# A change to a kernel

A Trainium2 kernel in Tile for eight cores. Each change is traced through the code before it is run; then its result is given, and at the end why.

## The inputs

From the reference program:

~~~python
D_MODEL = 1024
BATCH = 1
SEQ = 1024
DEPTH = 1
HEAD_DIM = 64
NSA_HEADS = 8
NSA_KV_HEADS = 2
SWA_HEADS = 8
SWA_KV_HEADS = 2
CMP_BLOCK = 32
CMP_STRIDE = 16
CMP_HIDDEN = 256
SLC_BLOCK = 64
N_SELECT = 16
NSA_WINDOW = 512
SWA_WINDOW = 128
Q_BLOCK = 128
RMS_EPS = 1e-6
NEG = -1e30
BIG = 1e30
NSA_WIDTH = NSA_HEADS * HEAD_DIM
SWA_WIDTH = SWA_HEADS * HEAD_DIM
KV_NSA = NSA_KV_HEADS * HEAD_DIM
KV_SWA = SWA_KV_HEADS * HEAD_DIM
SPLIT_SIZES = (NSA_WIDTH, 2 * KV_NSA, 2 * KV_NSA, 2 * KV_NSA, 3 * NSA_HEADS, NSA_WIDTH,
               SWA_WIDTH, 2 * KV_SWA, SWA_WIDTH, 2 * D_MODEL)
D_IN = sum(SPLIT_SIZES)
kernel_name = 'hybrid_nsa_swa_sink_gated_block'
_drawn_inputs = setup_float32
def setup_float32(seed: int = 0) -> dict:
    key = jax.random.key(0)
    ks = jax.random.split(key, 20)
    D, L, dh = D_MODEL, DEPTH, HEAD_DIM
    nrm = lambda k, shape, fan: jax.random.normal(k, shape, jnp.float32) * (fan ** -0.5)
    return {
        'x': jax.random.normal(ks[0], (BATCH, SEQ, D), jnp.float32),
        'c': jax.random.normal(ks[1], (BATCH, D), jnp.float32),
        'w_ada': nrm(ks[2], (L, D, 3 * D), D) * 0.5,
        'b_ada': 0.01 * jax.random.normal(ks[3], (L, 3 * D), jnp.float32),
        'g_pre': 1.0 + 0.05 * jax.random.normal(ks[4], (L, D), jnp.float32),
        'g_post': 1.0 + 0.05 * jax.random.normal(ks[5], (L, D), jnp.float32),
        'w_in': nrm(ks[6], (L, D, D_IN), D),
        'pe_cmp_k': 0.02 * jax.random.normal(ks[7], (L, CMP_BLOCK, dh), jnp.float32),
        'pe_cmp_v': 0.02 * jax.random.normal(ks[8], (L, CMP_BLOCK, dh), jnp.float32),
        'w_cmp_k1': nrm(ks[9], (L, CMP_BLOCK * dh, CMP_HIDDEN), CMP_BLOCK * dh),
        'w_cmp_k2': nrm(ks[10], (L, CMP_HIDDEN, dh), CMP_HIDDEN),
        'w_cmp_v1': nrm(ks[11], (L, CMP_BLOCK * dh, CMP_HIDDEN), CMP_BLOCK * dh),
        'w_cmp_v2': nrm(ks[12], (L, CMP_HIDDEN, dh), CMP_HIDDEN),
        'w_o_nsa': nrm(ks[13], (L, NSA_WIDTH, D), NSA_WIDTH),
        'w_o_swa': nrm(ks[14], (L, SWA_WIDTH, D), SWA_WIDTH),
        'w_out': nrm(ks[15], (L, D, D), D),
        'sinks': jax.random.normal(ks[16], (L, SWA_HEADS), jnp.float32),
    }
def setup_float32(seed=0):
    import zlib
    import numpy as np
    out = dict(_drawn_inputs(seed))
    spreads = {}
    factors = {'b_ada': 4.259, 'pe_cmp_k': 64.0, 'pe_cmp_v': 8.0}
    for name, (base, spread) in spreads.items():
        noise = np.random.default_rng([zlib.crc32(name.encode()), seed]).standard_normal(out[name].shape)
        drawn = base * np.exp(spread * noise) if base else spread * noise
        out[name] = __import__('jax').numpy.asarray(drawn.astype(out[name].dtype))
    for name, factor in factors.items():
        out[name] = (out[name] * factor).astype(out[name].dtype)
    return out
def setup_inputs():
    return {k: jnp.asarray(v).astype(jnp.bfloat16) for k, v in setup_float32(0).items()}
~~~

## The kernel

This version passes the check below.

~~~python
import functools
import ml_dtypes
import numpy as np
import concourse.bass as bass
from concourse import mybir
from concourse.kernels.custom_comms.operand import DstId
from concourse.libnrt import get_dma_mask_from_physical, logical_to_physical_core_id
BF = mybir.dt.bfloat16
F32 = mybir.dt.float32
ACT = mybir.ActivationFunctionType
ALU = mybir.AluOpType
AX = mybir.AxisListType
N = 8
S = 1024
D = 1024
P = 128
DH = 64
NCB = 63
NEG = -1e30
EPS = 1e-6
KA = 100
SINK = 64
def input_shard_spec():
    ax = ("core_a", "core_b", "hbm")
    return {
        "x": (None, "hbm", None),
        "w_cmp_k1": (None, None, ("core_b", "hbm")),
        "w_cmp_v1": (None, None, ("core_b", "hbm")),
    }
def _const_tables():
    i = np.arange(P)
    ident = np.eye(P)
    q, k = i[:, None], i[None, :]
    diag_s = np.where(k > q, NEG, 0.0)
    far_s = np.where(k <= q, NEG, 0.0)
    qpos = np.arange(S)
    end = 16 * np.arange(NCB) + 31
    cm = np.where(qpos[:, None] >= end[None, :], 0.0, NEG)
    cm_s = cm.reshape(8, P, NCB).transpose(1, 0, 2).reshape(P, 8 * NCB)
    ones = np.ones((P, P))
    run = np.concatenate([far_s, np.zeros((P, 3 * P)), diag_s], 1)
    c1 = np.concatenate([ident, 32.0 * ident, ones, run, far_s, diag_s, cm_s], 1)
    cm_t = np.full((P, S), NEG)
    cm_t[:NCB] = cm.T
    cm_t[SINK] = 0.0
    return c1.astype(ml_dtypes.bfloat16), cm_t.astype(ml_dtypes.bfloat16)
def _aug_tables():
    t = np.zeros((8, 5, KA - 64, S), np.float64)
    j = np.arange(S)
    end = 16 * np.arange(64) + 31
    for h in range(8):
        sl = 2.0 ** (-(h + 1))
        t[h, 0, 32] = 1.0
        t[h, 0, 33] = 1.0
        t[h, 0, 34] = -sl * (j // 128) * 128
        t[h, 0, 35] = -sl * (j % 128)
        for kind, row in ((1, 0), (2, 1), (3, 3)):
            t[h, kind, row] = 1.0
            t[h, kind, 32] = sl * (j // 128) * 128
            t[h, kind, 33] = sl * (j % 128)
            t[h, kind, 34] = 1.0
            t[h, kind, 35] = 1.0
        t[h, 4, 2, :64] = 1.0
        t[h, 4, 32, :64] = sl * (end // 128) * 128
        t[h, 4, 33, :64] = sl * (end % 128)
        t[h, 4, 34, :64] = 1.0
        t[h, 4, 35, :64] = 1.0
        t[h, 4, 3, SINK] = 1.0
    return t.astype(ml_dtypes.bfloat16)
@functools.cache
def _phys(node, logical):
    return logical_to_physical_core_id(logical, node, trn_type="TRN2")
def _chip(arm):
    r = arm.logical % N
    base = arm.logical - r
    return r, [_phys(arm.node_id_4, base + t) for t in range(N)], int(arm) % 128
def _masks(me, cores, per):
    order = sorted(range(len(cores)), key=lambda t: bin(get_dma_mask_from_physical(me, cores[t])).count("1"))
    taken, out = 0, [0] * len(cores)
    for t in order:
        free = get_dma_mask_from_physical(me, cores[t]) & ~taken
        mine = [e for e in range(16) if free >> e & 1][:per]
        assert len(mine) == per
        out[t] = sum(1 << e for e in mine)
        taken |= out[t]
    return out
def kernel(tc, ins, outs):
    nc = tc.nc
    out = outs[0]
    w_in = ins["w_in"]
    c1_np, cmt_np = _const_tables()
    c1_d = nc.inline_tensor(c1_np, name="tab_c1")
    cmt_d = nc.inline_tensor(cmt_np, name="tab_cmt")
    aug_d = nc.inline_tensor(_aug_tables(), name="tab_aug")
    ET = mybir.EngineType
    with tc.sbuf_pool(name="sb", bufs=1) as sb, tc.sbuf_pool(name="wk", bufs=2) as wk, tc.psum_pool(
        name="ps", bufs=6
    ) as psA, tc.psum_pool(name="pso", bufs=2) as psO:
        def T(name, shape, dt=BF):
            return sb.tile(shape, dt, name=name)
        def bank():
            return psA.tile([P, 512], F32, name="bank", tag="bank")
        def tileO():
            return psO.tile([P, 512], F32, name="op", tag="op")
        xn_mine = T("xn_mine", [P, 4, 8, P])
        xn_all = T("xn_all", [P, 8, 8, P])
        mod_mine = T("mod_mine", [P, 2], F32)
        mod_all = T("mod_all", [P, 8, 2], F32)
        gate_mine = T("gate_mine", [P, 1], F32)
        gate_all = T("gate_all", [P, 8, 1], F32)
        kraw = T("kraw", [P, S])
        ka = {b: T("ka_" + b, [P, S]) for b in ("s", "w", "b")}
        va = {b: T("va_" + b, [P, 8, 65]) for b in ("s", "w", "b")}
        gi_mine = T("gi_mine", [P, 8, 4], F32)
        gi = T("gi", [P, 8, 4], F32)
        hid_mine = T("hid_mine", [P, 64])
        hid = T("hid", [P, 2, 128])
        rec_a = T("rec_a", [P, 2, 4, 64])
        rec_b = T("rec_b", [P, 2, 4, 64])
        rec_o = T("rec_o", [P, 2, 8, 512])
        shared = [xn_all[:], mod_all[:], gate_all[:], gi[:], kraw[:], hid[:], rec_a[:], rec_b[:], rec_o[:]]
        shared += [ka[b][0:64, :] for b in ka] + [va[b][:] for b in va]
        def row_of(r, ph):
            return (r % 2) * 512 + ph * 256 + (r // 2) * 64
        with tc.collective(replica_groups=[list(range(N))], shared_outs=shared, sems=14) as cc, tc.manual_schedule(
            engines={ET.SP, ET.PE}
        ):
            e0, e1, eg, e2, e5, _ = cc.sems[:6]
            e3 = [cc.sems[5], cc.sems[12]]
            loc4 = cc.sems[13]
            e4 = cc.sems[6:10]
            loc = cc.sems[10]
            eb = cc.sems[11]
            def transfer(arm, phys, mask, sem, pieces):
                to = DstId(rid=arm.pa.rid, pnc=phys % N)
                return bass.RemoteDMATransfer(
                    dma_engine_mask=mask,
                    pieces=[
                        ([src], [bass.Dst(dst, rid=to.rid, pnc=to.pnc, write_sem=sem.sem)]) for src, dst in pieces
                    ],
                )
            def exchange(build, local=None):
                for arm in tc.SwitchCoreId([ET.Pool], n=512):
                    r, cores, me = _chip(arm)
                    tr = build(arm, r, cores, me)
                    if tr:
                        cc.remote_dma_fused(tr, local_sem=local)
            x_h = T("x_h", [P, 4, D])
            xv = ins["x"][0].rearrange("(t p) d -> p t d", p=P)
            cT = T("cT", [P, 8])
            bT = T("bT", [P, 3])
            gpre = T("gpre", [P, 8])
            epsd = T("epsd", [P, 2], F32)
            nc.vector.memset(epsd[:, 0:1], EPS * D)
            nc.vector.memset(epsd[:, 1:2], EPS)
            warm = T("warm", [P, 1], F32)
            c1 = T("c1", list(c1_np.shape))
            w_ada = T("w_ada", [P, 8, 384])
            wav = ins["w_ada"][0].rearrange("(k p) c -> p k c", p=P)
            nc.sync.dma_start(out=x_h[:, 0:1, :], in_=xv[:, 0:1, :])
            nc.scalar.dma_start(out=c1[:, 0:384], in_=c1_d[:, 0:384])
            nc.scalar.dma_start(out=cT[:], in_=ins["c"][0].rearrange("(k p) -> p k", p=P))
            nc.scalar.activation(out=warm[:], in_=epsd[:, 0:1], func=ACT.Sqrt)
            nc.sync.dma_start(out=x_h[:, 1:2, :], in_=xv[:, 1:2, :])
            nc.sync.dma_start(out=x_h[:, 2:4, :], in_=xv[:, 2:4, :])
            pid = nc.sync.partition_id()
            nc.sync.dma_start(out=w_ada[:, :, 0:256], in_=wav[:, :, bass.ds(pid * 256, 256)])
            nc.sync.dma_start(out=bT[:, 0:2], in_=ins["b_ada"][0, bass.ds(pid * 256, 256)].rearrange("(j p) -> p j", p=P))
            ident = c1[:, 0:128]
            ident32 = c1[:, 128:256]
            ones = c1[:, 256:384]
            run_s = c1[:, 384:1024]
            pair_s = c1[:, 1024:1280]
            cm_s = c1[:, 1280 : 1280 + 8 * NCB]
            w_sb = T("w_sb", [P, 8, 384])
            ws = T("ws", [P, 8, 384])
            wv = w_in[0].rearrange("(k p) c -> p k c", p=P)
            def wload(c0, n, col):
                nc.sync.dma_start(out=w_sb[:, :, c0 : c0 + n], in_=wv[:, :, bass.ds(col, n)])
            br = pid % 4
            gr = pid // 4
            kcol = 512 + br * 256 + (br // 3) * 1048 + gr * 64
            wload(0, 64, kcol)
            wload(64, 64, kcol + 128)
            nc.sync.dma_start(out=gpre[:], in_=ins["g_pre"][0].rearrange("(k p) -> p k", p=P))
            vsend = T("vsend", [P, 8, 65])
            vc = T("vc", [P, 130])
            negw = T("negw", [P, 8, 68])
            kc = T("kc", [P, P])
            pm = T("pm", [P, 8, 4, 4], F32)
            nc.gpsimd.memset(vsend[:], 1.0)
            nc.gpsimd.memset(negw[:], 0.0)
            nc.gpsimd.memset(vc[:], 0.0)
            nc.gpsimd.memset(vc[0:NCB, 64:65], 1.0)
            nc.gpsimd.memset(vc[SINK : SINK + 1, 129:130], 1.0)
            nc.gpsimd.memset(kc[0:64, :], 0.0)
            nc.gpsimd.memset(hid_mine[:], 0.0)
            nc.gpsimd.memset(gi_mine[:], 2.0)
            nc.gpsimd.memset(pm[:], 1e29)
            nc.gpsimd.memset(pm[:, :, 2, 0], 0.0)
            def norm(i):
                xt = x_h[:, i, :]
                ss = wk.tile([P, 1], F32, name="ss", bufs=4)
                if i % 2 == 0:
                    junk = wk.tile([P, D], BF, name="junk", bufs=1)
                    nc.scalar.activation(out=junk[:], in_=xt, func=ACT.Square, accum_out=ss[:])
                else:
                    junk2 = wk.tile([P, D], BF, name="junk2", bufs=1)
                    nc.vector.scalar_tensor_tensor(
                        out=junk2[:], in0=xt, scalar=1.0, in1=xt, op0=ALU.mult, op1=ALU.mult, accum_out=ss[:]
                    )
                rs = wk.tile([P, 1], F32, name="rs", bufs=4)
                nc.scalar.activation(out=rs[:], in_=ss[:], func=ACT.Sqrt, bias=epsd[:, 0:1])
                nc.vector.reciprocal(out=rs[:], in_=rs[:])
                dg = wk.tile([P, P], BF, name="dg", bufs=4)
                nc.vector.tensor_scalar(out=dg[:], in0=ident32, scalar1=rs[:], scalar2=None, op0=ALU.mult)
                for h in range(2):
                    tp = bank()
                    for k in range(4):
                        kk = 4 * h + k
                        nc.tensor.matmul(tp[:, k * P : (k + 1) * P], lhsT=x_h[:, i, kk * P : (kk + 1) * P], rhs=dg[:], start=True, stop=True)
                    dst = xn_mine[:, i, 4 * h : 4 * h + 4, :].rearrange("p k r -> p (k r)")
                    if h:
                        nc.scalar.copy(out=dst, in_=tp[:])
                    else:
                        nc.vector.tensor_copy(out=dst, in_=tp[:])
                def send_xn(arm, r, cores, me):
                    pair = [cores[r], cores[r ^ 1]]
                    m = _masks(me, pair, 8)
                    src = xn_mine[:, i].rearrange("p k s -> p (k s)")
                    dst = xn_all[:, (r % 2) * 4 + i].rearrange("p k s -> p (k s)")
                    return [transfer(arm, pair[t], m[t], e0, [(src, dst)]) for t in range(2)]
                exchange(send_xn, loc)
            wm0 = T("wm0", [P, 512])
            nc.vector.memset(wm0[:], 0.0)
            idle = bank()
            for _ in range(10):
                nc.tensor.matmul(idle[:], lhsT=wm0[:, 0:P], rhs=wm0[:], start=True, stop=True)
            norm(0)
            norm(1)
            mps = bank()
            for j in range(2):
                for k in range(8):
                    nc.tensor.matmul(
                        mps[:, j : j + 1], lhsT=w_ada[:, k, j * P : (j + 1) * P], rhs=cT[:, k : k + 1], start=k == 0, stop=k == 7
                    )
            nc.vector.tensor_tensor(out=mod_mine[:], in0=mps[:, 0:2], in1=bT[:, 0:2], op=ALU.add)
            def send_mod(arm, r, cores, me):
                m = _masks(me, cores, 2)
                return [transfer(arm, cores[t], m[t], e1, [(mod_mine[:], mod_all[:, r, :])]) for t in range(N)]
            exchange(send_mod, loc)
            norm(2)
            norm(3)
            idle = bank()
            for _ in range(5):
                nc.tensor.matmul(idle[:], lhsT=ident, rhs=x_h[:, 0, 0:512], start=True, stop=True)
            nc.scalar.activation(out=warm[:], in_=xn_mine[:, 3, 7, 0:1], func=ACT.Tanh)
            nc.vector.tensor_copy(out=w_sb[:, 0, 128:130], in_=xn_mine[:, 3, 3, 126:128])
            nc.scalar.copy(out=w_sb[:, 0, 130:132], in_=xn_mine[:, 3, 7, 126:128])
            wload(128, 64, pid * 64)
            wload(192, 64, pid * 64 + 1816)
            wg = T("wg", [P, 8, 24])
            nc.sync.dma_start(out=wg[:], in_=wv[:, :, 1280:1304])
            pe = T("pe", [32, 128])
            nc.sync.dma_start(out=pe[:, 0:64], in_=ins["pe_cmp_k"][0])
            nc.sync.dma_start(out=pe[:, 64:128], in_=ins["pe_cmp_v"][0])
            w1 = T("w1", [P, 32, 64])
            for kv, name in enumerate(("w_cmp_k1", "w_cmp_v1")):
                nc.sync.dma_start(
                    out=w1[64 * kv : 64 * kv + 64], in_=ins[name][0].rearrange("(t d) c -> d t c", t=32)
                )
            cc.wait_inc(e1, 16, acquire=[mod_all[:]])
            mod = mod_all[:].rearrange("p r j -> p (r j)")
            amul = T("amul", [P, 8], F32)
            nc.vector.scalar_tensor_tensor(out=amul[:], in0=mod[:, 8:16], scalar=1.0, in1=gpre[:], op0=ALU.add, op1=ALU.mult)
            hT = T("hT", [P, 8, P])
            pid_p = nc.gpsimd.partition_id()
            xn_halves = xn_mine[:].rearrange("p (f t) k (h r) -> p f t k h r", f=2, h=2)
            for k in range(8):
                nc.gpsimd.tensor_scalar(
                    out=hT[:, k, :].rearrange("p (f r) -> p f r", f=2),
                    in0=xn_halves[:, :, bass.ds(pid_p // 4, 1), k, bass.ds((pid_p // 2) % 2, 1), :].rearrange(
                        "p f o q r -> p (f o q) r"
                    ),
                    scalar1=amul[:, k : k + 1],
                    scalar2=mod[:, k : k + 1],
                    op0=ALU.mult,
                    op1=ALU.add,
                )
            shf = T("shf", [P, 8])
            nc.vector.tensor_copy(out=shf[:], in_=mod[:, 0:8])
            for k in range(8):
                nc.vector.tensor_scalar(
                    out=ws[:, k, 0:128], in0=w_sb[:, k, 0:128], scalar1=amul[:, k : k + 1], scalar2=None, op0=ALU.mult
                )
            pid_v = nc.vector.partition_id()
            bps = tileO()
            bc = T("bc", [P, 8], F32)
            def bias(j):
                for k in range(8):
                    nc.tensor.matmul(
                        bps[:, j : j + 1], lhsT=w_sb[:, k, j * P : (j + 1) * P], rhs=shf[:, k : k + 1], start=k == 0, stop=k == 7
                    )
            bias(0)
            idle = bank()
            for _ in range(5):
                nc.tensor.matmul(idle[:], lhsT=ident, rhs=x_h[:, 0, 0:512], start=True, stop=True)
            nc.vector.tensor_copy(out=bc[:, 0:1], in_=bps[:, 0:1])
            for k in range(8):
                nc.scalar.mul(out=ws[:, k, 128:256], in_=w_sb[:, k, 128:256], mul=amul[:, k : k + 1])
            cc.wait_inc(e0, 64, acquire=[xn_all[:]])
            def proj(j, h, between=None):
                ps = bank()
                for k in range(8):
                    if k == 4 and between:
                        between()
                    nc.tensor.matmul(
                        ps[:], lhsT=ws[:, k, j * P : (j + 1) * P], rhs=xn_all[:, 4 * h : 4 * h + 4, k, :], start=k == 0, stop=k == 7
                    )
                return ps
            kvT = T("kvT", [P, S])
            def values_of(h):
                vps = psO.tile([P, 4, 64], BF, name="vps", tag="op")
                for t in range(4):
                    nc.tensor.transpose(vps[:, t, :], kvT[64:128, (4 * h + t) * P : (4 * h + t + 1) * P], c1[64:128, 64:128])
                nc.vector.tensor_copy(out=vsend[:, 4 * h : 4 * h + 4, 0:64], in_=vps[:])
                def send_kv(arm, r, cores, me):
                    mates = cores[r - r % 4 : r - r % 4 + 4]
                    m = _masks(me, mates, 4)
                    b = r % 4
                    hs = slice(h * 512, (h + 1) * 512)
                    if b == 0:
                        pieces = [(kvT[:, hs], kraw[:, hs])]
                    else:
                        n = "swb"[b - 1]
                        vs = slice(4 * h, 4 * h + 4)
                        pieces = [
                            (kvT[0:64, hs], ka[n][0:64, hs]),
                            (vsend[:, vs].rearrange("p t c -> p (t c)"), va[n][:, vs].rearrange("p t c -> p (t c)")),
                        ]
                    return [transfer(arm, mates[t], m[t], e2, pieces) for t in range(4)]
                exchange(send_kv, loc)
            def kv_out(h, ps):
                m = h * 512 + (256 if h else 512)
                nc.vector.tensor_scalar(
                    out=kvT[:, h * 512 : m], in0=ps[:, 0 : m - h * 512], scalar1=bc[:, 0:1], scalar2=None, op0=ALU.add
                )
                if h:
                    nc.scalar.activation(out=kvT[:, m : m + 256], in_=ps[:, 256:512], func=ACT.Identity, bias=bc[:, 0:1])
            kv_out(0, proj(0, 0))
            kv_out(1, proj(0, 1, lambda: values_of(0)))
            bias(1)
            nc.vector.tensor_scalar(out=bc[:, 3:4], in0=bps[:, 1:2], scalar1=0.125, scalar2=None, op0=ALU.mult)
            peT = T("peT", [P, 32])
            hps = bank()
            hb = T("hb", [P, 2], F32)
            def hidden(col, n, rhs):
                for t in range(32):
                    for kv in range(2):
                        pr = slice(64 * kv, 64 * kv + 64)
                        nc.tensor.matmul(hps[pr, col : col + n], lhsT=w1[pr, t, :], rhs=rhs(pr, t), start=t == 0, stop=t == 31)
            def positions():
                pps = psO.tile([P, 32], BF, name="pps", tag="op")
                nc.tensor.transpose(pps[:], pe[:], c1[0:32, 0:32])
                nc.vector.tensor_copy(out=peT[:], in_=pps[:])
                hidden(64, 1, lambda pr, t: peT[pr, t : t + 1])
                nc.vector.tensor_copy(out=hb[:, 0:1], in_=hps[:, 64:65])
                nc.vector.tensor_scalar(out=hb[:, 1:2], in0=hps[:, 64:65], scalar1=0.5, scalar2=None, op0=ALU.mult)
            q2 = T("q2", [P, 2, S])
            qa, qb = q2[:, 0, :], q2[:, 1, :]
            for h in range(2):
                hs = slice(h * 512, (h + 1) * 512)
                ps = proj(1, h, None if h else lambda: values_of(1))
                if h == 0:
                    positions()
                nc.vector.tensor_scalar(
                    out=qa[0:64, hs], in0=ps[0:64, :], scalar1=0.125, scalar2=bc[0:64, 3:4], op0=ALU.mult, op1=ALU.add
                )
                nc.scalar.activation(out=qb[0:64, hs], in_=ps[64:128, :], func=ACT.Identity, scale=0.125, bias=bc[64:128, 3:4])
            zs = T("zs", [P, S])
            def z_half(h, between=None):
                ps = proj(2, h, between)
                thz = wk.tile([P, 512], BF, name="thz", bufs=1)
                zl = wk.tile([P, 512], BF, name="zl", bufs=1)
                def finish():
                    nc.scalar.activation(out=thz[:], in_=ps[:], func=ACT.Tanh, scale=0.5, bias=bc[:, 4:5])
                    nc.scalar.activation(out=zl[:], in_=ps[:], func=ACT.Identity, bias=bc[:, 2:3])
                    nc.vector.scalar_tensor_tensor(
                        out=zs[:, h * 512 : (h + 1) * 512], in0=thz[:], scalar=1.0, in1=zl[:], op0=ALU.add, op1=ALU.mult
                    )
                return finish
            wb = {"s": (ka["s"], va["s"], qa), "w": (ka["w"], va["w"], qa), "b": (ka["b"], va["b"], qb)}
            def blocks(b, i):
                lo = {"s": 0, "w": max(0, i - 4), "b": max(0, i - 1)}[b]
                far = {"s": -1, "w": i - 4, "b": i - 1}[b]
                return [(j, "diag" if j == i else "far" if j == far else "") for j in range(lo, i + 1)]
            def row_max_unit(i, unit):
                qs = slice(i * P, (i + 1) * P)
                ps = bank()
                segs = []
                for u, (b, j, m, part) in enumerate(unit):
                    if segs and segs[-1][0] == b:
                        segs[-1][2] += 1
                        segs[-1][4].append(m)
                    else:
                        segs.append([b, u, 1, j, [m], part])
                for b, u0, n, j0, ms, part in segs:
                    kt, _, qt = wb[b]
                    c = slice(u0 * P, (u0 + n) * P)
                    nc.tensor.matmul(ps[:, c], lhsT=qt[0:KA, qs], rhs=kt[0:KA, j0 * P : (j0 + n) * P], start=True, stop=True)
                for b, u0, n, j0, ms, part in segs:
                    c = slice(u0 * P, (u0 + n) * P)
                    res = pm[:, i, "swcb".index(b), part : part + 1]
                    if any(ms):
                        m0 = (j0 - i + 1 if b == "b" else j0 - i + 4) * P
                        nc.vector.tensor_tensor_reduce(
                            out=rmj[:, 0 : n * P],
                            in0=ps[:, c],
                            in1=(pair_s if b == "b" else run_s)[:, m0 : m0 + n * P],
                            scale=-1.0,
                            scalar=1e29,
                            op0=ALU.add,
                            op1=ALU.min,
                            accum_out=res,
                        )
                    else:
                        nc.vector.tensor_reduce(out=res, in_=ps[:, c], axis=AX.X, op=ALU.max, negate=True)
            rmj = T("rmj", [P, 512])
            def row_max_units(i):
                blk = [("b", j, m, 0) for j, m in blocks("b", i)]
                for b in "ws":
                    bl = blocks(b, i)
                    if b == "s" and len(blk) % 4 and len(bl) > 4 - len(blk) % 4 and len(bl) <= 4:
                        blk += [None] * (4 - len(blk) % 4)
                    base = len(blk)
                    parts = [(base + u) // 4 for u in range(len(bl))]
                    for u, (j, m) in enumerate(bl):
                        blk.append((b, j, m, parts[u] - parts[0]))
                res = []
                for u in range(0, len(blk), 4):
                    res.append([x for x in blk[u : u + 4] if x])
                return res
            def put_max(i):
                nc.vector.tensor_reduce(out=negw[:, i, 64:68], in_=pm[:, i], axis=AX.X, op=ALU.min)
                ps = bank()
                nc.tensor.matmul(ps[0:68, 0:128], lhsT=negw[:, i, :], rhs=ident, start=True, stop=True)
                nc.scalar.copy(out=q2[64:68, :, i * P : (i + 1) * P], in_=ps[64:68, 0:128].unsqueeze(1).to_broadcast([4, 2, P]))
            def scores(unit):
                ps = bank()
                for u, (i, b, j, m, _, _) in enumerate(unit):
                    qs = slice(i * P, (i + 1) * P)
                    c = slice(u * P, (u + 1) * P)
                    if b == "c":
                        nc.tensor.matmul(ps[:, c], lhsT=ident, rhs=cmt[:, qs], start=True, stop=False)
                        nc.tensor.matmul(ps[:, c], lhsT=kc[0:KA, :], rhs=qa[0:KA, qs], start=False, stop=True)
                    else:
                        kt, _, qt = wb[b]
                        nc.tensor.matmul(ps[:, c], lhsT=kt[0:KA, j * P : (j + 1) * P], rhs=qt[0:KA, qs], start=True, stop=True)
                w = len(unit) * P
                pt = wk.tile([P, 512], BF, name="pt", bufs=6)
                nc.scalar.activation(out=pt[:, :w], in_=ps[:, :w], func=ACT.Exp)
                for u, (i, b, j, m, _, _) in enumerate(unit):
                    c = slice(u * P, (u + 1) * P)
                    if m == "diag":
                        nc.gpsimd.affine_select(
                            out=pt[:, c], in_=pt[:, c], pattern=[[1, P]], base=0, channel_multiplier=-1, compare_op=ALU.is_ge, fill=0.0
                        )
                    elif m == "far":
                        nc.gpsimd.affine_select(
                            out=pt[:, c], in_=pt[:, c], pattern=[[-1, P]], base=-1, channel_multiplier=1, compare_op=ALU.is_ge, fill=0.0
                        )
                return pt
            ops = {}
            ons = {}
            def values(unit, pt):
                for u, (i, b, j, m, first, last) in enumerate(unit):
                    if i not in ops:
                        ops[i] = tileO()
                    op = ops[i]
                    lhsT = pt[:, u * P : (u + 1) * P]
                    if b == "c":
                        nc.tensor.matmul(op[:, 65:130], lhsT=lhsT, rhs=vc[:, 65:130], start=False, stop=True)
                        nc.tensor.matmul(op[:, 0:65], lhsT=lhsT, rhs=vc[:, 0:65], start=True, stop=True)
                        finish_a(i)
                    else:
                        o0 = {"b": 65, "w": 130, "s": 195}[b]
                        nc.tensor.matmul(
                            op[:, o0 : o0 + 65], lhsT=lhsT, rhs=wb[b][1][:, j, :], start=first, stop=last and b != "b"
                        )
            def finish_a(i):
                o4 = ops[i][:, 0:260].rearrange("p (b c) -> p b c", c=65)
                sm = wk.tile([P, 4], F32, name="sm")
                nc.vector.scalar_tensor_tensor(
                    out=sm[:], in0=o4[:, :, 64], scalar=1e-30, in1=gi[:, i, :], op0=ALU.max, op1=ALU.mult
                )
                rc = wk.tile([P, 4], F32, name="rc")
                nc.vector.reciprocal(out=rc[:], in_=sm[:])
                on = ons[i] = wk.tile([P, 4, 64], BF, name="on")
                nc.vector.tensor_tensor(
                    out=on[:], in0=o4[:, :, 0:64], in1=rc[:].unsqueeze(2).to_broadcast([P, 4, 64]), op=ALU.mult
                )
            ogT = T("ogT", [P, S])
            def finish_b(i):
                qs = slice(i * P, (i + 1) * P)
                on = ons.pop(i)
                ops.pop(i)
                tp = bank()[:, 0:128]
                nc.tensor.matmul(tp[64:128, :], lhsT=on[:, 1, :], rhs=ident, start=True, stop=True)
                for n, b in enumerate((0, 2, 3)):
                    nc.tensor.matmul(tp[0:64, :], lhsT=on[:, b, :], rhs=ident, start=n == 0, stop=n == 2)
                nc.vector.tensor_tensor(out=ogT[:, qs], in0=tp, in1=zs[:, qs], op=ALU.mult)
            def merge(g):
                ps = bank()
                for c in range(4):
                    for k in range(8):
                        nc.tensor.matmul(
                            ps[:, c * P : (c + 1) * P],
                            lhsT=wm[:, k, (4 * g + c) * P : (4 * g + c + 1) * P],
                            rhs=hT[:, k, :],
                            start=k == 0,
                            stop=k == 7,
                        )
                nc.scalar.activation(out=mt_all[:, g].rearrange("p c r -> p (c r)"), in_=ps[:], func=ACT.Tanh, scale=0.5)
            mt_all = T("mt_all", [P, 4, 4, P])
            def gate_row():
                cc.wait_inc(eg, 16, acquire=[gate_all[:]])
                gp = T("gp", [P, 8])
                nc.vector.tensor_tensor(out=gp[:], in0=gate_all[:].rearrange("p r j -> p (r j)"), in1=gpost[:], op=ALU.mult)
                ps = bank()
                for k in range(4):
                    for h in range(2):
                        nc.tensor.matmul(
                            ps[64 * h : 64 * h + 64, k * P : (k + 1) * P],
                            lhsT=gp[:, 4 * h + k : 4 * h + k + 1].to_broadcast([P, 64]),
                            rhs=ident,
                            start=True,
                            stop=True,
                        )
                nc.scalar.copy(out=grow[:], in_=ps[:])
            def row_max(i):
                for u in row_max_units(i):
                    row_max_unit(i, u)
            gpost = T("gpost", [P, 8])
            def aug(dst, kind, n):
                nc.sync.dma_start(out=dst, in_=aug_d[bass.ds(pid, 1), kind, :, :n].rearrange("o r c -> (o r) c"))
            nc.vector.tensor_copy(out=qa[64:KA, 0:2], in_=vsend[64:KA, 7, 62:64])
            nc.vector.tensor_copy(out=w_sb[:, 0, 256:258], in_=vsend[:, 7, 62:64])
            nc.vector.tensor_copy(out=w_sb[:, 0, 320:322], in_=vsend[:, 7, 62:64])
            nc.vector.tensor_copy(out=w_ada[:, 0, 256:258], in_=vsend[:, 7, 62:64])
            sink = T("sink", [P, 1])
            nc.sync.dma_start(out=sink[:], in_=ins["sinks"][0:1, bass.ds(pid, 1)].broadcast_to([P, 1]))
            aug(qa[64:KA], 0, S)
            aug(qb[64:KA], 0, S)
            aug(ka["s"][64:KA], 1, S)
            aug(ka["w"][64:KA], 2, S)
            aug(ka["b"][64:KA], 3, S)
            nc.sync.dma_start(out=c1[:, 384:], in_=c1_d[:, 384:])
            nc.sync.dma_start(out=w_ada[:, :, 256:384], in_=wav[:, :, bass.ds(pid * 128 + 2048, 128)])
            nc.sync.dma_start(out=bT[:, 2:3], in_=ins["b_ada"][0, bass.ds(pid * 128 + 2048, 128)].rearrange("(j p) -> p j", p=P))
            wload(256, 64, pid * 64 + 1304)
            wload(320, 64, pid * 64 + 2584)
            aug(kc[64:KA], 4, P)
            w2 = T("w2", [P, 2, 2, 64])
            nc.sync.dma_start(out=w2[:, 0], in_=ins["w_cmp_k2"][0].rearrange("(c p) d -> p c d", p=P))
            nc.sync.dma_start(out=w2[:, 1], in_=ins["w_cmp_v2"][0].rearrange("(c p) d -> p c d", p=P))
            cmt = T("cmt", [P, S])
            nc.sync.dma_start(out=cmt[:], in_=cmt_d[:, :])
            nc.sync.dma_start(out=gpost[:], in_=ins["g_post"][0].rearrange("(k p) -> p k", p=P))
            nc.sync.dma_start(out=kc[96:97, SINK : SINK + 1], in_=ins["sinks"][0:1, bass.ds(pid, 1)])
            xres = T("xres", [P, 2, 512])
            gps = bank()
            for k in range(8):
                nc.tensor.matmul(gps[:, 0:24], lhsT=hT[:, k, :], rhs=wg[:, k, :], start=k == 0, stop=k == 7)
            gx = T("gx", [P, 24], F32)
            nc.scalar.activation(out=gx[:], in_=gps[:, 0:24], func=ACT.Tanh, scale=0.5)
            nc.vector.tensor_scalar(out=gx[:], in0=gx[:], scalar1=0.25, scalar2=0.25, op0=ALU.mult, op1=ALU.add)
            nc.vector.tensor_scalar(out=gx[:], in0=gx[:], scalar1=1e-30, scalar2=None, op0=ALU.max)
            for c, j in ((0, 0), (2, 2), (3, 1)):
                nc.vector.reciprocal(out=gi_mine[:, :, c], in_=gx[:, 8 * j : 8 * j + 8])
            def send_branch(arm, r, cores, me):
                m = _masks(me, cores, 2)
                res = []
                for t in range(N):
                    pieces = []
                    for ph in range(2):
                        r0 = row_of(r, ph)
                        pieces.append((gi_mine[64 * ph : 64 * ph + 64, t, :], gi[r0 % P : r0 % P + 64, r0 // P, :]))
                    res.append(transfer(arm, cores[t], m[t], eb, pieces))
                return res
            exchange(send_branch, loc)
            grow = T("grow", [P, 512])
            def gate_send():
                mps = bank()
                for k in range(8):
                    nc.tensor.matmul(mps[:, 0:1], lhsT=w_ada[:, k, 256:384], rhs=cT[:, k : k + 1], start=k == 0, stop=k == 7)
                nc.vector.tensor_tensor(out=gate_mine[:], in0=mps[:, 0:1], in1=bT[:, 2:3], op=ALU.add)
                def send_gate(arm, r, cores, me):
                    m = _masks(me, cores, 2)
                    return [transfer(arm, cores[t], m[t], eg, [(gate_mine[:], gate_all[:, r, :])]) for t in range(N)]
                exchange(send_gate, loc)
            nsink = T("nsink", [P, 1], F32)
            nc.vector.tensor_scalar(out=nsink[:], in0=sink[:], scalar1=-1.0, scalar2=None, op0=ALU.mult)
            nc.vector.tensor_scalar(out=pm[:, :, 3, 3], in0=pm[:, :, 3, 3], scalar1=nsink[:], scalar2=None, op0=ALU.min)
            cc.wait_inc(e2, 32, acquire=[kraw[:]] + [ka[b][0:64, :] for b in ka] + [va[b][:] for b in va])
            kr = kraw[:].rearrange("p (b t) -> p b t", t=16)
            hidden(0, NCB, lambda pr, t: kr[pr, t // 16 : t // 16 + NCB, t % 16])
            hth = T("hth", [P, 64], F32)
            hsb = T("hsb", [P, 64], F32)
            nc.scalar.activation(out=hth[:, 0:NCB], in_=hps[:, 0:NCB], func=ACT.Tanh, scale=0.5, bias=hb[:, 1:2])
            nc.vector.tensor_scalar(out=hsb[:, 0:NCB], in0=hps[:, 0:NCB], scalar1=hb[:, 0:1], scalar2=None, op0=ALU.add)
            nc.vector.scalar_tensor_tensor(
                out=hid_mine[:, 0:NCB], in0=hth[:, 0:NCB], scalar=1.0, in1=hsb[:, 0:NCB], op0=ALU.add, op1=ALU.mult
            )
            def send_hid(arm, r, cores, me):
                mates = cores[r - r % 4 : r - r % 4 + 4]
                m = _masks(me, mates, 4)
                b = r % 4
                pieces = [
                    (hid_mine[64 * v : 64 * v + 64], hid[64 * (b % 2) : 64 * (b % 2) + 64, b // 2, 64 * v : 64 * v + 64])
                    for v in range(2)
                ]
                return [transfer(arm, mates[t], m[t], e5, pieces) for t in range(4)]
            exchange(send_hid, loc)
            gate_send()
            cc.wait_inc(
                loc,
                16 * 10,
                acquire_for_writing=[xn_mine[:], mod_mine[:], kvT[:], vsend[:], gate_mine[:], hid_mine[:], gi_mine[:]],
                block_collective=True,
            )
            wm = T("wm", [P, 8, 2 * D])
            woa = T("woa", [P, 4, D])
            wob = T("wob", [P, 4, D])
            wout = T("wout", [P, 8, D])
            xg = ins["x"][0].rearrange("(f g p) c -> g p f c", f=2, g=4)
            nc.vector.tensor_copy(out=wm[:, 0, 0:2], in_=hid_mine[:, 60:62])
            nc.vector.tensor_copy(out=wm[:, 0, 2:3], in_=gate_mine[:])
            for h in range(2):
                nc.sync.dma_start(out=wm[:, :, h * D : (h + 1) * D], in_=wv[:, :, 3096 + h * D : 3096 + (h + 1) * D])
            nc.sync.dma_start(out=woa[:], in_=ins["w_o_nsa"][0].rearrange("(k p) d -> p k d", p=P))
            nc.sync.dma_start(out=wob[:], in_=ins["w_o_swa"][0].rearrange("(k p) d -> p k d", p=P))
            for h in range(2):
                nc.sync.dma_start(
                    out=xres[64 * h : 64 * h + 64],
                    in_=xg[bass.ds(pid // 2, 1), :, :, h * 512 : (h + 1) * 512].rearrange("o p f c -> (o p) f c"),
                )
            nc.sync.dma_start(out=wout[:], in_=ins["w_out"][0].rearrange("(k p) d -> p k d", p=P))
            def finish_cmp():
                cc.wait_inc(e5, 16, acquire=[hid[:]])
                kcp = bank()
                for c in range(2):
                    nc.tensor.matmul(kcp[0:64, 0:NCB], lhsT=w2[:, 0, c, :], rhs=hid[:, c, 0:NCB], start=c == 0, stop=c == 1)
                for c in range(2):
                    nc.tensor.matmul(kcp[0:NCB, 64:128], lhsT=hid[:, c, 64 : 64 + NCB], rhs=w2[:, 1, c, :], start=c == 0, stop=c == 1)
                nc.vector.tensor_scalar(out=kc[0:64, :NCB], in0=kcp[0:64, 0:NCB], scalar1=0.5, scalar2=None, op0=ALU.mult)
                nc.scalar.mul(out=vc[0:NCB, 0:64], in_=kcp[0:NCB, 64:128], mul=0.5)
            def max_cmp():
                cps = bank()
                nc.tensor.matmul(cps[:, 0 : 8 * NCB], lhsT=ident, rhs=cm_s, start=True, stop=False)
                for t in range(8):
                    nc.tensor.matmul(
                        cps[:, t * NCB : (t + 1) * NCB], lhsT=qa[0:KA, t * P : (t + 1) * P], rhs=kc[0:KA, 0:NCB], start=False, stop=t == 7
                    )
                nc.vector.tensor_reduce(
                    out=pm[:, :, 2, 0], in_=cps[:, 0 : 8 * NCB].rearrange("p (t c) -> p t c", t=8), axis=AX.X, op=ALU.max, negate=True
                )
            row_max(0)
            bias(2)
            nc.vector.tensor_copy(out=bc[:, 2:3], in_=bps[:, 2:3])
            nc.vector.tensor_scalar(out=bc[:, 4:5], in0=bps[:, 2:3], scalar1=0.5, scalar2=None, op0=ALU.mult)
            for k in range(8):
                nc.scalar.mul(out=ws[:, k, 256:384], in_=w_sb[:, k, 256:384], mul=amul[:, k : k + 1])
            put_max(0)
            z_done = z_half(0)
            row_max(4)
            z_done()
            mt = mt_all[:].rearrange("p g c r -> p (g c) r")
            yss = T("yss", [P, 2, 2], F32)
            yb0 = T("yb0", [P, 2], F32)
            yrs = T("yrs", [P, 2], F32)
            ysum = T("ysum", [P, 2], F32)
            yg = T("yg", [P, 2, 2, 256])
            fin = T("fin", [P, 2, 2, 256])
            us = [T(f"u{ph}", [P, 8, 64]) for ph in range(2)]
            def output_u(ph, hs=(0, 1)):
                if 0 in hs:
                    cc.wait_inc(e3[ph], 16, acquire=[rec_a[:, ph], rec_b[:, ph]])
                for h in hs:
                    ya, yb = bank(), bank()
                    for dst, w, rec in ((ya, woa, rec_a), (yb, wob, rec_b)):
                        for c in range(4):
                            for k in range(4):
                                nc.tensor.matmul(
                                    dst[:, c * 64 : (c + 1) * 64],
                                    lhsT=w[:, k, (4 * h + c) * P : (4 * h + c + 1) * P],
                                    rhs=rec[:, ph, k, :],
                                    start=k == 0,
                                    stop=k == 3,
                                )
                    t12 = []
                    for n, src in enumerate((ya, yb)):
                        t = wk.tile([P, 4, 64], BF, name=f"t{n}")
                        t12.append(t)
                        nc.vector.scalar_tensor_tensor(
                            out=t[:],
                            in0=mt[:, 8 * n + 4 * h : 8 * n + 4 * h + 4, 64 * ph : 64 * ph + 64],
                            scalar=1.0,
                            in1=src[:, 0:256].rearrange("p (c r) -> p c r", c=4),
                            op0=ALU.add,
                            op1=ALU.mult,
                        )
                    nc.vector.tensor_tensor(out=us[ph][:, 4 * h : 4 * h + 4, :], in0=t12[0][:], in1=t12[1][:], op=ALU.add)
            yos = {}
            def output_y(ph, kk):
                if kk == 0:
                    yos[ph] = [bank() for _ in range(2)]
                yo = yos[ph]
                for n in range(2):
                    for k in range(4 * kk, 4 * kk + 4):
                        for h in range(2):
                            c0 = h * 512 + n * 256
                            nc.tensor.matmul(
                                yo[n][64 * h : 64 * h + 64, 0:256],
                                lhsT=us[ph][:, k, :],
                                rhs=wout[:, k, c0 : c0 + 256],
                                start=k == 0,
                                stop=k == 7,
                            )
            def output_g(ph):
                yo = yos[ph]
                for n in range(2):
                    jk = wk.tile([P, 256], BF, name="jk")
                    nc.scalar.activation(out=jk[:], in_=yo[n][:, 0:256], func=ACT.Square, scale=0.5, accum_out=yss[:, ph, n : n + 1])
                stats(ph)
                for n in range(2):
                    nc.vector.tensor_tensor(out=yg[:, ph, n, :], in0=yo[n][:, 0:256], in1=grow[:, n * 256 : (n + 1) * 256], op=ALU.mult)
            def stats(ph):
                nc.vector.tensor_tensor(out=ysum[:, ph : ph + 1], in0=yss[:, ph, 0:1], in1=yss[:, ph, 1:2], op=ALU.add)
                for h in range(2):
                    nc.vector.tensor_scalar(
                        out=yb0[64 * h : 64 * h + 64, ph : ph + 1],
                        in0=ysum[64 - 64 * h : 128 - 64 * h, ph : ph + 1],
                        scalar1=4.0 / D,
                        scalar2=4.0 * EPS,
                        op0=ALU.mult,
                        op1=ALU.add,
                    )
            def output_fin(ph):
                nc.scalar.activation(out=yrs[:, ph : ph + 1], in_=ysum[:, ph : ph + 1], func=ACT.Sqrt, bias=yb0[:, ph : ph + 1], scale=4.0 / D)
                nc.vector.reciprocal(out=yrs[:, ph : ph + 1], in_=yrs[:, ph : ph + 1])
                for n in range(2):
                    sl = slice(n * 256, (n + 1) * 256)
                    nc.vector.scalar_tensor_tensor(
                        out=fin[:, ph, n, :], in0=yg[:, ph, n, :], scalar=yrs[:, ph : ph + 1], in1=xres[:, ph, sl], op0=ALU.mult, op1=ALU.add
                    )
                    def send_out(arm, r, cores, me):
                        m = _masks(me, [cores[0]], 8)[0]
                        return [transfer(arm, cores[0], m, e4[2 * ph + n], [(fin[:, ph, n, :], rec_o[:, ph, r, sl])])]
                    exchange(send_out, loc4)
            def store(ph):
                rows = out[0].rearrange("(e f g p) c -> f p g e c", e=2, f=2, g=4)[ph]
                for arm in tc.SwitchCoreId([ET.Pool, ET.SP], n=512):
                    r, cores, me = _chip(arm)
                    if r == 0:
                        for n in range(2):
                            cc.wait_inc(e4[2 * ph + n], 64, acquire=[rec_o[:, ph, :, n * 256 : (n + 1) * 256]])
                        for h in range(2):
                            for e in range(2):
                                nc.sync.dma_start(
                                    out=rows[:, :, e, h * 512 : (h + 1) * 512],
                                    in_=rec_o[64 * h : 64 * h + 64, ph].rearrange("p (g e) c -> p e g c", e=2)[:, e],
                                )
            def send_o(ph):
                def build(arm, r, cores, me):
                    m = _masks(me, cores, 2)
                    pr = slice(64 * (r % 2), 64 * (r % 2) + 64)
                    res = []
                    for t in range(N):
                        rows = slice(row_of(t, ph), row_of(t, ph) + 64)
                        pieces = [(ogT[0:64, rows], rec_a[pr, ph, r // 2, :]), (ogT[64:128, rows], rec_b[pr, ph, r // 2, :])]
                        res.append(transfer(arm, cores[t], m[t], e3[ph], pieces))
                    return res
                exchange(build)
            SEQ = [0, 4, 1, 5, 2, 6, 3, 7]
            POS = {i: n for n, i in enumerate(SEQ)}
            LAG = 2
            pending = []
            due = {}
            step = 0
            def drain(keep):
                while len(pending) > keep:
                    unit, pt = pending.pop(0)
                    for x in [x for x in due if due[x] <= step or any(POS[x] == POS[y[0]] - 2 for y in unit)]:
                        del due[x]
                        finish_b(x)
                        if POS[x] == 3:
                            send_o(0)
                    values(unit, pt)
                    for x in unit:
                        if x[1] == "c":
                            due[x[0]] = step + 3
            for pos, i in enumerate(SEQ):
                blk = [(SEQ[pos - 1], "c", 0, "", True, True)] if pos > 1 and pos != 4 else []
                for b in "wsb":
                    bl = blocks(b, i)
                    blk += [(i, b, j, m, u == 0, u == len(bl) - 1) for u, (j, m) in enumerate(bl)]
                if pos in (1, 3, 7):
                    blk.append((0 if pos == 1 else i, "c", 0, "", True, True))
                units = [blk[u : u + 4] for u in range(0, len(blk), 4)]
                nxt = [SEQ[x] for x in ([2], [3, 4])[pos]] if pos < 2 else SEQ[pos + 3 : pos + 4]
                ahead = [(x, u) for x in nxt for u in row_max_units(x)]
                for n, unit in enumerate(units):
                    pt = scores(unit)
                    if pos == 0:
                        finish_cmp()
                        z_done = z_half(1, max_cmp)
                        put_max(SEQ[1])
                        put_max(SEQ[0])
                        cc.wait_inc(eb, 16, acquire=[gi[:]])
                    if n == max(1, len(units) - 2) and 0 < pos < 7:
                        put_max(SEQ[pos + 1])
                    take = len(ahead) if n == len(units) - 1 else -(-len(ahead) // (len(units) - n))
                    for x, u in ahead[:take]:
                        row_max_unit(x, u)
                    ahead = ahead[take:]
                    drain(LAG - 1)
                    pending.append((unit, pt))
                    step += 1
                    if pos == 1 and n == 1:
                        z_done()
                    if n == 1 and pos in (2, 3, 4):
                        merge(pos - 2)
                    if pos == 4 and n == 0:
                        gate_row()
                    if pos == 5 and n == 1:
                        merge(3)
                    if pos == 7 and n == 1:
                        output_u(0)
            drain(1)
            step += 1
            for x in list(due):
                if x != SEQ[7]:
                    del due[x]
                    finish_b(x)
            drain(0)
            output_y(0, 0)
            finish_b(SEQ[7])
            send_o(1)
            nc.scalar.activation(out=warm[:], in_=ogT[:, 7 * P : 7 * P + 1], func=ACT.Sqrt, scale=0.0)
            output_y(0, 1)
            output_g(0)
            output_fin(0)
            output_u(1)
            output_y(1, 0)
            output_y(1, 1)
            output_g(1)
            output_fin(1)
            store(0)
            store(1)
            cc.wait_inc(loc4, 32, acquire_for_writing=[fin[:]], block_collective=True)
~~~

## The check

Each version is built for the chip and then run in the instruction-level simulator with its race detector on. The run must end, and the outputs must be finite and agree with the reference within bounds. A version can fail by a data race, a semaphore race, a deadlock, NaN or inf, wrong values, a read of memory that it has not written, or a refusal by the build. The simulator fills memory that was never written with NaN and refuses most reads of bytes that still belong to an earlier tile. Tile gives a tile its slot at its first write; tiles of one tag take their slots in the order in which the code first writes them, while other ready work may be reordered; a deadlock over slots is found when the kernel is built.

## Change 1, to the kernel above

~~~diff
--- before.py
+++ after.py
@@ -119,10 +119,12 @@
         rec_b = T("rec_b", [P, 2, 4, 64])
         rec_o = T("rec_o", [P, 2, 8, 512])
         shared = [xn_all[:], mod_all[:], gate_all[:], gi[:], kraw[:], hid[:], rec_a[:], rec_b[:], rec_o[:]]
+        rec_own = T("rec_own", [P, 2, 2, 32])
+        shared += [rec_own[:]]
         shared += [ka[b][0:64, :] for b in ka] + [va[b][:] for b in va]
         def row_of(r, ph):
             return (r % 2) * 512 + ph * 256 + (r // 2) * 64
-        with tc.collective(replica_groups=[list(range(N))], shared_outs=shared, sems=14) as cc, tc.manual_schedule(
+        with tc.collective(replica_groups=[list(range(N))], shared_outs=shared, sems=15) as cc, tc.manual_schedule(
             engines={ET.SP, ET.PE}
         ):
             e0, e1, eg, e2, e5, _ = cc.sems[:6]
@@ -131,6 +133,7 @@
             e4 = cc.sems[6:10]
             loc = cc.sems[10]
             eb = cc.sems[11]
+            own = cc.sems[14]
             def transfer(arm, phys, mask, sem, pieces):
                 to = DstId(rid=arm.pa.rid, pnc=phys % N)
                 return bass.RemoteDMATransfer(
@@ -755,6 +758,8 @@
                     )
                     def send_out(arm, r, cores, me):
                         m = _masks(me, [cores[0]], 8)[0]
+                        if r == 0:
+                            return [transfer(arm, cores[0], m, own, [(fin[:, ph, n, 0:32], rec_own[:, ph, n])])]
                         return [transfer(arm, cores[0], m, e4[2 * ph + n], [(fin[:, ph, n, :], rec_o[:, ph, r, sl])])]
                     exchange(send_out, loc4)
             def store(ph):
@@ -762,13 +767,18 @@
                 for arm in tc.SwitchCoreId([ET.Pool, ET.SP], n=512):
                     r, cores, me = _chip(arm)
                     if r == 0:
+                        for h in range(2):
+                            nc.sync.dma_start(
+                                out=rows[:, 0, 0, h * 512 : (h + 1) * 512],
+                                in_=fin[64 * h : 64 * h + 64, ph].rearrange("p n c -> p (n c)"),
+                            )
                         for n in range(2):
-                            cc.wait_inc(e4[2 * ph + n], 64, acquire=[rec_o[:, ph, :, n * 256 : (n + 1) * 256]])
+                            cc.wait_inc(e4[2 * ph + n], 56, acquire=[rec_o[:, ph, :, n * 256 : (n + 1) * 256]])
                         for h in range(2):
                             for e in range(2):
                                 nc.sync.dma_start(
-                                    out=rows[:, :, e, h * 512 : (h + 1) * 512],
-                                    in_=rec_o[64 * h : 64 * h + 64, ph].rearrange("p (g e) c -> p e g c", e=2)[:, e],
+                                    out=rows[:, 1 - e :, e, h * 512 : (h + 1) * 512],
+                                    in_=rec_o[64 * h : 64 * h + 64, ph].rearrange("p (g e) c -> p e g c", e=2)[:, e, 1 - e :],
                                 )
             def send_o(ph):
                 def build(arm, r, cores, me):
@@ -857,4 +867,7 @@
             output_fin(1)
             store(0)
             store(1)
+            for arm in tc.SwitchCoreId([ET.Pool, ET.SP], n=512):
+                if _chip(arm)[0] == 0:
+                    cc.wait_inc(own, 32, acquire=[rec_own[:]])
             cc.wait_inc(loc4, 32, acquire_for_writing=[fin[:]], block_collective=True)
~~~

### Trace

1. The hunks in order.
 - New tile `rec_own` [128, 2, 2, 32] BF in pool `sb`, appended to `shared`; `sems=14` becomes 15.
 - `own = cc.sems[14]`.
 - `send_out`: on r == 0 the piece becomes `fin[:, ph, n, 0:32]` to `rec_own[:, ph, n]`, counted on `own` rather than `e4[2 * ph + n]`.
 - `store`: two SP DMAs per `ph` from `fin` straight to `out`; the e4 waits go from 64 to 56; the `rec_o` stores skip one slot.
 - End: on r == 0, `cc.wait_inc(own, 32, acquire=[rec_own[:]])`, before the `loc4` wait.

2. Semaphore index. `cc.sems[:6]` and `cc.sems[6:10]` cover 0 to 9, `loc` is 10, `eb` 11, `e3` takes 5 and 12, `loc4` 13. Index 14 exists with 15 semaphores and nobody else uses it. The Trainium skill gives 256 hardware semaphores per core on its overview page, of which some are reserved, so one more is a small demand.

3. What does one transfer add to its remote semaphore? The old constants answer it: e1 has 8 senders with 2 engines each and waits for 16; e0 has 2 senders × 8 engines × 4 tiles = 64; e2 has 4 × 4 × 2 = 32. One increment per engine in the mask fits all three. `send_out` uses `_masks(me, [cores[0]], 8)`, so 8 per sender. The old e4 count was 8 × 8 = 64. Core 0 now counts elsewhere, leaving 7 × 8 = 56, which is the new constant. `own` gets 8 for each of (ph, n) = (0,0), (0,1), (1,0), (1,1): 32 in all, and the wait is for 32. Since each count is the complete total, no partial set of increments can satisfy a wait early.

4. Does the local semaphore still reach its total? `exchange(send_out, loc4)` runs four times, and each core issues one transfer of 8 engines: 4 × 8 = 32. Core 0 still sends something each time, with the same mask, so its `loc4` also reaches 32. The count stands on all eight cores.

5. Shapes of the own transfer. `fin` is [128, 2, 2, 256], so `fin[:, ph, n, 0:32]` is [128, 32]; `rec_own[:, ph, n]` is [128, 32]. Both are BF with contiguous 64-byte rows. The four destinations are disjoint. The mask for core 0 to itself is the same call the old code made on r == 0.

6. Who reads `rec_own`? No instruction reads its values; the final wait only acquires it. NaN fill in it cannot travel. It enters `shared` alongside `rec_o`, before the collective opens.

7. Direct store mapping. `rows` has dims p, g, e, c, with row = e·512 + ph·256 + g·64 + p. `row_of(r, ph)` is (r % 2)·512 + ph·256 + (r // 2)·64, so r = 0 is g = 0, e = 0. `rows[:, 0, 0, h*512:(h+1)*512]` is [64, 512]. The source `fin[64h:64h+64, ph]` is [64, 2, 256], flattened to [64, 512]. Column check: `output_y` uses c0 = h·512 + n·256 on partitions 64h, so flat position n·256 + c is output column h·512 + n·256 + c. The same places reached `out` before through `rec_o[:, ph, 0, sl]`. Values agree.

8. Remaining stores. e = 0: `rows[:, 1:, 0]` is [64, 3, 512] and the source `[:, 0, 1:]` gives g = 1 to 3, slots r = 2, 4, 6. e = 1: `rows[:, 0:, 1]` is [64, 4, 512] and slots r = 1, 3, 5, 7. With step 7, slot 0 plus seven others gives eight blocks of 64 rows per ph, each written once. No two DMAs write the same bytes of `out`, so their unordered completion does not matter.

9. Is `rec_o[:, ph, 0, :]` read unwritten? The e = 0 slice starts at g = 1 and the e = 1 slice has only odd slots. Slot 0 is named in `shared` and in `acquire`; nothing loads its bytes. Closed.

10. Could the SP DMA read `fin` before VectorE writes it? The writers are `scalar_tensor_tensor(out=fin[:, ph, n, :], ...)` for both n, in `output_fin(ph)`, traced before `store`. `fin` is an ordinary tile, so the read-after-write dependency is tracked and SP waits for those writes. For ph = 0 and 1 both calls to `output_fin` precede `store(0)`.

11. Can that read collide with the outgoing remote DMA? Both only read `fin`. Nothing writes `fin` afterwards; the last line's `acquire_for_writing=[fin[:]]` changes no bytes. The kernel already reads `vsend` and `xn_mine` locally after sending them, before the `loc` wait.

12. Could a wait block forever? On core 0, Pool issues four `send_out` transfers before `store(0)`. The other seven cores issue theirs without waiting for core 0's stores. SP's new DMAs precede the e4 wait in their own `store` call, and the data they read comes from VectorE alone. The `own` wait depends on transfers already issued. Arms with r != 0 wait on neither e4 nor `own`, and receive no increments on `own`. No cycle appears.

13. Space, in bytes per partition with 32-byte padding. The exchange tiles: `xn_mine` and `xn_all` 24576, four small ones 160, `kraw` and `ka` 8192, `va` 3168, gates and hidden 896, `rec_a`/`rec_b` 2048, `rec_o` 16384: 55424. The late weights: `wm` 32768, `woa` and `wob` 16384, `wout` 16384: 65536. The other `sb` tiles come to about 69600 (`x_h` 8192, `w_ada`, `w_sb`, `ws` 18432, `c1` 3584, `w1`, `q2`, `mt_all` 12288, the rest small). `wk` is 17792: `pt` 6144, junk pair 4096, `dg` 1024, `thz`/`zl` 2048, the rest 4480. The sum is about 208350 against about 208 KiB (the Trainium skill's SBUF page). About 4500 bytes remain; `rec_own` takes 256. It fits.

14. Operands. The new DMAs issue on SP, with SBUF sources and a DRAM destination, no cast and a contiguous last dim; partitions come from dim 0 alone, as the SBUF page asks. No engine start-partition rule is touched.

15. Weighing. Counts 56, 32 and 32 match the engines that post them, the output blocks tile exactly, and slot 0 is never loaded. The riskiest new access is the direct SP read of `fin`; the tracked write in `output_fin` closes it. The forecast is a pass, with residual doubt over dependencies from DMAs inside a core arm.

Verdict before the run: it passes the check (chance of passing: 88 in 100).

### Result

The version passed the check.

## Why change 1 passed

A near version deadlocked:

~~~text
concourse.bass_interp.DeadlockException: Deadlock detected!
 Core 0 deadlocked waiting for Sem114 (collective_13_88), sem=0 is_ge 32 in instruction I-29412
 Core 0 deadlocked waiting for Sem97 (barrier_Pool_Activation_PE_DVE_SP_release), sem=0 is_ge 1 in instruction I-29421
~~~

From that version to this one:

~~~diff
--- before.py
+++ after.py
@@ -120,8 +120,10 @@
         rec_o = T("rec_o", [P, 2, 8, 512])
         shared = [xn_all[:], mod_all[:], gate_all[:], gi[:], kraw[:], hid[:], rec_a[:], rec_b[:], rec_o[:]]
+        rec_own = T("rec_own", [P, 2, 2, 32])
+        shared += [rec_own[:]]
         shared += [ka[b][0:64, :] for b in ka] + [va[b][:] for b in va]
         def row_of(r, ph):
             return (r % 2) * 512 + ph * 256 + (r // 2) * 64
-        with tc.collective(replica_groups=[list(range(N))], shared_outs=shared, sems=14) as cc, tc.manual_schedule(
+        with tc.collective(replica_groups=[list(range(N))], shared_outs=shared, sems=15) as cc, tc.manual_schedule(
             engines={ET.SP, ET.PE}
         ):
@@ -132,4 +134,5 @@
             loc = cc.sems[10]
             eb = cc.sems[11]
+            own = cc.sems[14]
             def transfer(arm, phys, mask, sem, pieces):
                 to = DstId(rid=arm.pa.rid, pnc=phys % N)
@@ -755,7 +758,7 @@
                     )
                     def send_out(arm, r, cores, me):
+                        m = _masks(me, [cores[0]], 8)[0]
                         if r == 0:
-                            return []
-                        m = _masks(me, [cores[0]], 8)[0]
+                            return [transfer(arm, cores[0], m, own, [(fin[:, ph, n, 0:32], rec_own[:, ph, n])])]
                         return [transfer(arm, cores[0], m, e4[2 * ph + n], [(fin[:, ph, n, :], rec_o[:, ph, r, sl])])]
                     exchange(send_out, loc4)
@@ -865,3 +868,6 @@
             store(0)
             store(1)
+            for arm in tc.SwitchCoreId([ET.Pool, ET.SP], n=512):
+                if _chip(arm)[0] == 0:
+                    cc.wait_inc(own, 32, acquire=[rec_own[:]])
             cc.wait_inc(loc4, 32, acquire_for_writing=[fin[:]], block_collective=True)
~~~

The version holds because core 0 still sends. The wait most easily broken is the last line, `cc.wait_inc(loc4, 32, acquire_for_writing=[fin[:]], block_collective=True)`. With `block_collective=True` it runs as a Pool wait on every core (settled tool fact).

`exchange(send_out, loc4)` runs four times, and `exchange` calls `cc.remote_dma_fused(tr, local_sem=local)` only under `if tr:`. In this version core 0 returns `transfer(arm, cores[0], m, own, ...)` with eight engines, so its `loc4` reaches 4 × 8 = 32.

The near version returned `[]` on `r == 0`. The call was skipped four times and nothing incremented core 0's `loc4`. The message fits: core 0 waits for `collective_13`, which is `cc.sems[13]`, with sem=0 against 32, in I-29412. The second line, the barrier release at 0 in I-29421, is likely the rest of the core waiting behind Pool.

The remote counts also close: seven senders × 8 = 56 on `e4`, and four own transfers × 8 = 32 on `own`. Slot 0 of `rec_o` is never loaded, since the e = 0 store starts at g = 1, and the direct SP reads of `fin` follow the VectorE writes in `output_fin`. The deciding rule comes from the code and the message.

On a chip. No chip run of this version is shown, and a pass in the simulator leaves that open.

The trace in hindsight. Step 4 decided it: "Core 0 still sends something each time, with the same mask, so its `loc4` also reaches 32"; the near version's sem=0 against 32 confirms that count from the other side. Step 15 put the greatest risk on the SP read of `fin`, a place the near version's deadlock does not concern.

Step 12 is false in "receive no increments on `own`": no transfer reaches `own` on the other cores, but the join pads their count up to 32 (settled tool fact). Its wording of SP DMAs that "precede the e4 wait" reads as if the wait ran at that point; it only declares a count, which the later reads of `rec_o` wait for. The outcome does not change.

Without `rec_own` the space sum recounts to 208320 bytes, about 4500 below the limit, close to the rounded figures of step 13. The result settles the doubt over dependencies from DMAs in a core arm.

To carry over. When a core is taken out of a send whose helper skips empty transfer lists, recount that core's local semaphore against the final blocking wait as well as the receivers' counts.
